# A change to a kernel

A Trainium2 kernel in raw Bass. Each change is traced through the code before it is run; then its result is given, and at the end why.

## The inputs

From the reference program:

~~~python
D_MODEL = 1024
BATCH = 1
SEQ = 512
DEPTH = 2
N_A_LAYERS = DEPTH // 2
N_B_LAYERS = DEPTH - N_A_LAYERS
SSM_GROUP = 16
SSM_GROUPS = D_MODEL // SSM_GROUP
SSM_STATE = 64
SSM_CHUNK = 128
DT_MIN = 1e-3
DT_MAX = 1e-1
HEAD_DIM = 64
N_HEADS = D_MODEL // HEAD_DIM
N_KV_HEADS = N_HEADS // 4
GQA_GROUP = N_HEADS // N_KV_HEADS
WINDOW = 128
ATTN_BLOCK = 128
ROPE_THETA = 500000.0
ROT_DIM = HEAD_DIM // 4
D_FF = 4 * D_MODEL
PLE_DIM = 256
RMS_EPS = 1e-6
NEG_INF = -1e30
RET_HEADS = 8
RET_DK = 64
RET_DV = 128
RET_CHUNK = 128
CONV_W = 1024
CONV_K = 3
MLA_HEADS = 8
MLA_NOPE = 128
MLA_ROPE = 64
MLA_DV = 128
Q_LORA = 384
KV_LORA = 256
ROPE_BASE = 10000.0
EPS = 1e-6
N_EVEN = (DEPTH + 1) // 2
N_ODD = DEPTH // 2
RET_QK = RET_HEADS * RET_DK
RET_V = RET_HEADS * RET_DV
EVEN_SPLITS = (RET_QK, RET_QK, RET_V, RET_V, CONV_W, CONV_W, CONV_W, CONV_W)
EVEN_IN = sum(EVEN_SPLITS)
EVEN_MIX = RET_V + CONV_W
MLA_QK = MLA_NOPE + MLA_ROPE
MLA_V = MLA_HEADS * MLA_DV
def setup_inputs(seed=0):
    out = dict(first_inputs(seed))
    for name, value in second_inputs(seed + 1).items():
        if name != "x":
            out[name + "_2"] = value
    return out
def setup_inputs(seed=0):
    import zlib
    import numpy as np
    out = dict(_drawn_inputs(seed))
    spreads = {}
    factors = {'norm_mix': 3.442,
     'ssm_lambda_re': 8.0,
     'kv_norm': 5.161,
     'attn_sinks': 3.323,
     'norm_ple': 8.0,
     'post_norm_2': 2.852,
     'even_conv_b_2': 8.0,
     'ret_gn_2': 5.016,
     'q_a_norm_2': 8.0,
     'kv_a_norm_2': 4.708}
    for name, (base, spread) in spreads.items():
        noise = np.random.default_rng([zlib.crc32(name.encode()), seed]).standard_normal(out[name].shape)
        drawn = base * np.exp(spread * noise) if base else spread * noise
        out[name] = __import__('jax').numpy.asarray(drawn.astype(out[name].dtype))
    for name, factor in factors.items():
        out[name] = (out[name] * factor).astype(out[name].dtype)
    return out
~~~

## The kernel

This version passes the check below. Parts that the changes do not touch are left out, as marked.

~~~python
from contextlib import ExitStack
import numpy as np
import concourse.bass as bass
from concourse import mybir
F32 = mybir.dt.float32
FR = mybir.dt.float32r
I32 = mybir.dt.int32
ALU = mybir.AluOpType
ACT = mybir.ActivationFunctionType
AX_X = mybir.AxisListType.X
P = 128
TOK = 512
D = 1024
KT = D // P
# ... lines 15 to 27 left out
HD, NKV, GQA, WIN = 64, 4, 4, 128
# ... lines 29 to 67 left out
GC = {}
_c = 0
for _name, _n in [("mix1", 8), ("kvn", 8), ("mlp0", 8), ("mlp1", 8), ("ple0", 8), ("ple1", 8), ("fin", 8), ("pre0", 8), ("pre1", 8),
                  ("post0", 8), ("post1", 8), ("gn", 8), ("qa", 3), ("kva", 2), ("cw", 24), ("cb", 8), ("sink", 16)]:
    GC[_name] = slice(_c, _c + _n)
    _c += _n
NGC = _c
# ... lines 75 to 77 left out
PI_B = float(np.float32(np.round((TWO_PI - PI_A) * 2**20) / 2**20))
PI_C = float(TWO_PI - PI_A - PI_B)
# ... lines 80 to 85 left out
    def link(self, ins):
        ins.then_inc(self.sem, 1)
        self.n += 1
        self.eng.wait_ge(self.sem, self.now())
    def each(self, i, per):
        self.at, self.first = (i, per), self.n
    def done(self, count):
        assert self.n - self.first == self.at[1], (self.n - self.first, self.at[1])
        self.n, self.at = self.first + self.at[1] * count, None
def program(nc, a):
    with ExitStack() as top:
        def sem(name):
            return top.enter_context(nc.semaphore(name))
        def area(stack, name, shape, dt=F32):
            return stack.enter_context(nc.sbuf_tensor(name, shape, dt))
        ps = top.enter_context(nc.psum_tensor("ps", [P, 8, 512], F32))
        NRM, SX, SY, SZ = 4, 5, 6, 7
        QB = (SZ, NRM)
        raw = area(top, "raw", [P, RING, D])
        cst = area(top, "cst", [P, NCC])
        gp = area(top, "gp", [P, NGC])
        with ExitStack() as s5:
            Wc = area(s5, "Wc", [P, GR, NC])
            Wsn = area(s5, "Wsn", [P, GR, NC])
            pEr = area(s5, "pEr", [P, ST, GR])
            pEi = area(s5, "pEi", [P, ST, GR])
            sEi = area(s5, "sEi", [P, ST, GR])
            area(s5, "pad_e", [P, 2 * GR * GH - 3 * ST * GR])
            E = area(s5, "E", [P, 2, SG, P])
            bt = area(s5, "bt", [P, W8])
            vsw, zsw = (area(s5, n, [P, 512])[:, :] for n in ("vsw", "zsw"))
            vsb = area(s5, "vsb", [P, 512])
            zz = area(s5, "zz", [P, 4, 512])
            z1, z2, z3 = (zz[:, k, :] for k in range(3))
            dec = zz[:, 3, :].rearrange("p (g c) -> p g c", g=SG)
            yt = zz[:, :, :].rearrange("p (s b) (t g h) -> p s (b t) g h", s=2, g=SG, h=GH)
            T = area(s5, "T", [P, 2, ST * GH, GR // 2])
            S = area(s5, "S", [P, GR, NC])
            u = area(s5, "u", [P, GR, NC])
            gch = area(s5, "gch", [P, GR])
            bB = area(s5, "bB", [P, 2, GR * GH])
            ET = area(s5, "ET", [P, SG, P])
            d16 = area(s5, "d16", [GH, D])
            tab = area(s5, "tab", [P, 26, GR])
            bC = area(s5, "bC", [P, 2, GR * GH])
            pwr = area(s5, "pwr", [P, ST + 1, GR])
            pwi = area(s5, "pwi", [P, ST + 1, GR])
            kst = area(s5, "kst", [P, 2, GH, GR // 2])
            blk = area(s5, "blk", [P, P])
            ssum = area(s5, "ssum", [P, 3, NC])
            lam = area(s5, "lam", [P, 3, GR])
            G = area(s5, "G", [P, 2, SG, P])
            diag = G[0:GH, 0, :, :].rearrange("p g n -> p (g n)")
        main = top.enter_context(ExitStack())
        whi = area(main, "whi", [P, RING, D], FR)
        wlo = area(main, "wlo", [P, RING, D], FR)
        with ExitStack() as p0:
            X = {"P": tuple(area(p0, "P" + part, [P, 2, TOK], FR) for part in "hl")}
        h = area(main, "h", [P, KT, TOK])
        rcos = area(main, "rcos", [P, TOK])
        rsin = area(main, "rsin", [P, TOK])
        ev = area(main, "ev", [P, 2, TOK])
        sg = area(main, "sg", [P, TOK])
        sq = area(main, "sq", [P, TOK])
        acc = area(main, "acc", [P, TOK])
        std = area(main, "std", [P, TOK])
        rstd = area(main, "rstd", [P, TOK])
        cols = area(main, "cols", [P, 64])
        def pair(stack, name, tiles=KT):
            X[name] = (area(stack, name + "h", [P, tiles, TOK], FR), area(stack, name + "l", [P, tiles, TOK], FR))
        pair(main, "A")
        with ExitStack() as st:
            pair(st, "C")
            with ExitStack() as st2:
                pair(st2, "B")
                ple = area(st2, "ple", [P, KT, TOK])
            with ExitStack() as st2:
                q1 = area(st2, "q1", [P, 8, TOK])
                k1 = area(st2, "k1", [P, 2, TOK + P])
                kv1 = area(st2, "kv1", [P, 4, TOK])
# ... lines 166 to 171 stand in the diff
                q2 = area(st2, "q2", [P, 4, TOK])
                k2 = area(st2, "k2", [P, 4, TOK])
                v2 = area(st2, "v2", [P, NB, D])
                sgr = area(st2, "sgr", [P, KT, TOK])
                cu = area(st2, "cu", [P, TOK + 2])
                cy = area(st2, "cy", [P, TOK])
            with ExitStack() as st2:
                ybuf = area(st2, "ybuf", [P, KT, TOK])
        with ExitStack() as st2:
            area(st2, "pad_c", [P, 2 * KT * TOK])
            area(st2, "pad_b", [P, 3 * KT * TOK + 1048])
            rmask = area(st2, "rmask", [P, RH, P])
            xi = area(st2, "xi", [P, 4, P])
        with ExitStack() as st2:
            area(st2, "pad_c2", [P, 2 * KT * TOK])
            area(st2, "pad_b2", [P, 3 * KT * TOK + 1048])
            part = area(st2, "part", [P, 2, TOK])
        with ExitStack() as st:
            qn = area(st, "qn", [P, MH, TOK])
            kn = area(st, "kn", [P, MH, TOK])
            qr = area(st, "qr", [P, 4, TOK])
            krz = area(st, "krz", [P, 2, TOK])
            kr = krz[:, 0, :]
            v3 = area(st, "v3", [P, NB, D])
            cm = area(st, "cm", [P, TOK])
            sm3 = area(st, "sm3", [P, SLOTS, TOK])
            with ExitStack() as st2:
                pair(st2, "L", 5)
            with ExitStack() as st2:
                sg3 = area(st2, "sg3", [P, KT, TOK])
        ybuf3 = sg3
        raw_in = [sem(f"raw_in{r}") for r in range(RING)]
        hi_ready = sem("hi_ready")
        lo_ready = sem("lo_ready")
        seg_done = sem("seg_done")
        evac = sem("evac")
        x_hi = sem("x_hi")
        x_lo = sem("x_lo")
        to_act = sem("to_act")
        to_dve = sem("to_dve")
        ssq_ready = sem("ssq_ready")
        sq_used = sem("sq_used")
        sq_made = sem("sq_made")
        hsq_made = sem("hsq_made")
        nrm_ps = sem("nrm_ps")
        nrm_std = sem("nrm_std")
        last_sq, tok_rc, nrm_bc = sem("last_sq"), sem("tok_rc"), sem("nrm_bc")
        acc_add = sem("acc_add")
        rope_ps = sem("rope_ps")
        part_zero = sem("part_zero")
        rope_done = sem("rope_done")
        part_in = [sem("part_in0"), sem("part_in1")]
        vt_ps = sem("vt_ps")
        vt_done = sem("vt_done")
        silu_done = sem("silu_done")
        dve_ch, act_ch = sem("dve_ch"), sem("act_ch")
        in_cst, in_lam, in_bc, in_x, in_d = sem("in_cst"), sem("in_lam"), sem("in_bc"), sem("in_x"), sem("in_d")
        in_h, in_p, in_pos, in_k = sem("in_h"), sem("in_p"), sem("in_pos"), sem("in_k")
        in_a1, in_rt, in_cm = sem("in_a1"), sem("in_rt"), sem("in_cm")
        fin, out_sem = sem("fin"), sem("out_sem")
        tabs, ang, sq_x, ss_x, ss_ps, std_x, u_ready = (sem(n) for n in ("tabs", "ang", "sq_x", "ss_x", "ss_ps", "std_x", "u_ready"))
        c_ready = sem("c_ready")
        u_gain, turns, w_ready = sem("u_gain"), sem("turns"), sem("w_ready")
        e_ready, e_used, et_ps, et_sb, v_ps, v_sb, vp, d_ready, z_ready, zp, s_ready = (
            sem(n) for n in ("e_ready", "e_used", "et_ps", "et_sb", "v_ps", "v_sb", "vp", "d_ready", "z_ready", "zp", "s_ready"))
        k_out = sem("k_out")
        kst_ready, t_zero, g_ready, y_ps, yg_ready, yt_ps = (sem(n) for n in ("kst_ready", "t_zero", "g_ready", "y_ps", "yg_ready", "yt_ps"))
        toep = [sem("toep0"), sem("toep1")]
        sc_ps, sc_out, p_ready, pt_ps, pt_ready, o_ps, o_out = (sem(n) for n in ("sc_ps", "sc_out", "p_ready", "pt_ps", "pt_ready", "o_ps", "o_out"))
        rc_ready = sem("rc_ready")
        rk_ps, rs_ps, rk_sb, rs_sb, rkv_ps, rpv, r_ps, r_out = (
            sem(n) for n in ("rk_ps", "rs_ps", "rk_sb", "rs_sb", "rkv_ps", "rpv", "r_ps", "r_out"))
        def C(name):
            return cst[:, CC[name]]
        def gain(name, m):
            return gp[:, GC[name].start + m:GC[name].start + m + 1]
        eps = C("eps")
        M8 = 20
        U1 = 8 * 2 * 2
        PAIRS = U1 // 2
        U3 = MH * NB
        MSCALE = float(MN + MR) ** -0.5
        LAT_K = {"qb": 3, "kvb": 2}
        p_raw = tab[:, M8 - 16:M8, :].rearrange("p (k a) c -> p k (a c)", k=2)
        squares = (sq, cy)
        def over(x, axis, n):
            x = x.unsqueeze(axis)
            shape = list(x.shape)
            shape[axis] = n
            return x.to_broadcast(shape)
        def by_group(x):
            return x.rearrange("p (g h) -> p g h", h=GH)
        def matrices(eng, ch, out, tr, pw, pi, first, x, z, gs, op):
            def pws(p):
                return over(p[:, first:first + ST, gs].rearrange("p r g -> p g r"), 3, GH)
            def mat(x):
                return over(x[:, gs, :], 2, ST)
            def cols4(x):
                return x.rearrange("p (g r h) -> p g r h", r=ST, h=GH)
            eng.tensor_tensor(cols4(out), pws(pw), mat(x), ALU.mult)
# ... lines 272 to 286 left out
        def stats(un, k):
            return cols[:, 8 * (un % SLOTS1) + 2 * k:8 * (un % SLOTS1) + 2 * k + 2]
        def pair_stats(pair, k):
            s0 = 2 * pair % SLOTS1
            return cols[:, 8 * s0:8 * (s0 + 2)].rearrange("p (s k) -> p s k", s=2)[:, :, 2 * k:2 * k + 2]
        MX, NG, SUM, RC = range(4)
# ... lines 293 to 298 left out
        def _(sp):
            sp.dma_start(lam[:, :, :], a["lam"]).then_inc(in_lam, 16)
            sp.dma_start(cst[:, :], a["cst"]).then_inc(in_cst, 16)
            sp.dma_start(gp[:, :], a["gp"]).then_inc(in_cst, 16)
# ... lines 303 to 401 left out
                nc.gpsimd.tensor_tensor(X["P"][1][:, k, :], p_raw[:, k, :], X["P"][0][:, k, :].bitcast(F32), ALU.subtract).then_inc(x_lo, 1)
# ... lines 403 to 409 left out
        def _(act):
# ... lines 411 to 433 left out
            def high(dst, m, src, scale=None):
                if scale is None:
                    nc.scalar.activation(X[dst][0][:, m, :], src, ACT.Copy).then_inc(x_hi, 1)
                else:
                    nc.scalar.activation(X[dst][0][:, m, :], src, ACT.Copy, scale=scale).then_inc(x_hi, 1)
                xs[0] += 1
            def root(n, bias=eps):
                nrm[0] += 1
                act.wait_ge(nrm_ps, nrm[0])
                nc.scalar.activation(std[:, :], ps[:, NRM, :], ACT.Sqrt, bias=bias, scale=1.0 / n).then_inc(nrm_std, 1)
# ... lines 444 to 450 left out
            nc.scalar.activation(tab[:, 8, :], tab[:, 7, :], ACT.Sin, bias=C("halfpi"), scale=-1.0).then_inc(tabs, 1)
# ... lines 452 to 455 left out
            def gains(sl):
                for g in range(sl * SG, (sl + 1) * SG):
                    last = nc.scalar.activation(u[:, g, :], u[:, g, :], ACT.Copy, scale=gch[:, g:g + 1])
                last.then_inc(u_gain, 1)
            def rotations(q):
                gs = slice(q * GQ, (q + 1) * GQ)
                act.wait_ge(turns, q + 1)
                nc.scalar.activation(Wsn[:, gs, :], Wc[:, gs, :], ACT.Sin, scale=C("turn"))
                ch.link(nc.scalar.activation(Wc[:, gs, :], Wc[:, gs, :], ACT.Abs))
                nc.scalar.activation(Wc[:, gs, :], Wc[:, gs, :], ACT.Sin, bias=C("halfpi"), scale=-2 * PI_IN).then_inc(w_ready, 1)
# ... lines 466 to 468 left out
            nc.scalar.activation(ssum[:, 1, :], ssum[:, 0, :], ACT.Sqrt, bias=eps, scale=1.0 / D).then_inc(std_x, 1)
            gains(2)
            for sl in range(NSL):
# ... lines 472 to 486 left out
                nc.scalar.copy(dec[:, :, 1:NC], over(tab[:, M8, sl * SG:(sl + 1) * SG], 2, NC - 1)).then_inc(d_ready, 1)
# ... lines 488 to 530 left out
            nc.scalar.activation(rsin[:, :], rsin[:, :], ACT.Sin, scale=C("half"))
            answer(nc.scalar.activation(rcos[:, :], rcos[:, :], ACT.Sin, bias=C("halfpi"), scale=-1.0))
# ... lines 533 to 564 left out
            def gate(layer):
                ahead(f"gate{layer}", 0)
                root(D)
                for m in range(KT):
# ... lines 569 to 578 left out
                    else:
                        high("C", m, h[:, m, :], finpre[:, m:m + 1])
                        answer(nc.scalar.activation(cy[:, :], h[:, m, :], ACT.Square, scale=gain("fin", m)))
# ... lines 582 to 603 left out
            def exp1(pair):
                asked()
                for un in (2 * pair, 2 * pair + 1):
                    for n in range(2):
                        last = nc.scalar.activation(sm1[:, un % SLOTS1, n, :], sm1[:, un % SLOTS1, n, :], ACT.Exp, bias=stats(un, NG)[:, n:n + 1],
                                                    scale=float(HD) ** -0.5, accum_out=stats(un, SUM)[:, n:n + 1])
                answer(last)
            def norm1(pair):
                un = 2 * pair
                act.wait_ge(rc_ready, pair + 1)
                for n in range(2):
                    last = nc.scalar.activation(sm1[:, un % SLOTS1, n, 0:256], sm1[:, un % SLOTS1, n, 0:256], ACT.Copy, scale=stats(un, RC)[:, n:n + 1])
# ... lines 616 to 650 left out
            nc.scalar.activation(sq[:, :], ps[:, SX, :], ACT.Sqrt, bias=eps, scale=1.0 / D).then_inc(nrm_std, 1)
# ... lines 652 to 668 left out
            for t in range(8):
# ... lines 670 to 679 left out
                answer(nc.scalar.activation(cy[:, :], cu[:, 0:TOK], ACT.Identity, bias=gain("cb", t), scale=gain("cw", t)))
# ... lines 681 to 692 left out
            def post(name, ends):
# ... lines 694 to 704 left out
                nc.scalar.activation(tok_std, ps[:, SZ, 0:NB], ACT.Sqrt, bias=eps, scale=1.0 / D).then_inc(nrm_std, 1)
# ... lines 706 to 730 left out
            def exp3(un):
                n, q0 = (un % NB + 1) * P, 8 * (un % SLOTS)
                asked()
                answer(nc.scalar.activation(sm3[:, un % SLOTS, 0:n], sm3[:, un % SLOTS, 0:n], ACT.Exp, bias=cols[:, q0 + 1:q0 + 2],
                                            scale=MSCALE, accum_out=cols[:, q0 + 2:q0 + 3]))
# ... lines 736 to 759 left out
        def _(pe):
# ... lines 761 to 941 left out
            def scores1(pair):
                m = pair // 2
                pe.wait_ge(rope_done, 3 + m)
                if pair:
                    pe.wait_ge(sc_out, pair)
# ... lines 947 to 990 left out
            for pair in range(PAIRS):
# ... lines 992 to 1006 left out
                for un in (2 * pair, 2 * pair + 1):
                    for k in range(4):
                        last = nc.tensor.transpose(ps[:, 2 + un % 2, k * P:(k + 1) * P], sm1[:, un % SLOTS1, k // 2, k % 2 * P:(k % 2 + 1) * P], C("ident"))
# ... lines 1010 to 1131 left out
            def scores3(un):
                hh, n = un // NB, un % NB
                pe.wait_ge(rope_done, 19 + hh // 2 + 1)
                if un >= 2:
                    pe.wait_ge(sc_out, PAIRS + un - 1)
# ... lines 1137 to 1166 left out
        def _(dve):
# ... lines 1168 to 1180 left out
            def reduce_angle(x, k):
                ch.link(V.tensor_scalar(k, x, 1.0 / TWO_PI, ROUND, ALU.mult, ALU.add))
                ch.link(V.tensor_scalar(k, k, ROUND, None, ALU.subtract))
                for part in (PI_A, PI_B, PI_C):
                    ch.link(V.scalar_tensor_tensor(x, k, -part, x, ALU.mult, ALU.add))
# ... lines 1186 to 1193 left out
            V.tensor_tensor(den, t1, t2, ALU.add)
# ... lines 1195 to 1198 left out
            ch.link(V.tensor_tensor(cr, t1, t2, ALU.add))
# ... lines 1200 to 1205 left out
            ch.link(V.tensor_scalar(t1, th, ST / TWO_PI, ROUND, ALU.mult, ALU.add))
            ch.link(V.scalar_tensor_tensor(tn, t1, ROUND, tn, ALU.subtract, ALU.subtract))
            def cmul(o_r, o_i, a_r, a_i, b_r, b_i, s1, s2):
# ... lines 1209 to 1213 left out
                ch.link(V.tensor_tensor(o_i, s1, s2, ALU.add))
# ... lines 1215 to 1219 left out
            while m < ST:
                ab_r, ab_i = (over(pw[:, m, :], 1, m) for pw in (pwr, pwi))
# ... lines 1222 to 1225 left out
            cmul(pEr[:, :, :], pEi[:, :, :], pwr[:, 0:ST, :], pwi[:, 0:ST, :], over(cr, 1, ST), over(ci, 1, ST), s1, s2)
# ... lines 1227 to 1230 left out
            def turn_angles(q):
                gs = slice(q * GQ, (q + 1) * GQ)
                ch.link(V.tensor_tensor(Wc[:, gs, :], over(tn[:, gs], 2, NC), over(C("chunk"), 1, GQ), ALU.mult))
                ch.link(V.tensor_scalar(Wsn[:, gs, :], Wc[:, gs, :], ROUND, None, ALU.add))
# ... lines 1235 to 1239 left out
            def scan(sl):
# ... lines 1241 to 1246 left out
                ch.link(V.tensor_tensor(z1[:, :], z1[:, :], z2[:, :], ALU.add))
                dve.wait_ge(d_ready, sl + 1)
                V.tensor_tensor_scan(z2[:, :], dec[:, :, :].rearrange("p g c -> p (g c)"), z1[:, :], 0.0, ALU.mult, ALU.add).then_inc(z_ready, 1)
# ... lines 1250 to 1257 left out
            def inputs(sl):
# ... lines 1259 to 1264 left out
                matrices(V, ch, E[:, sl % 2, :, :].rearrange("p g n -> p (g n)"), bt[:, :], pEr, sEi, 0, b1, b2, gs, ALU.add).then_inc(e_ready, 1)
# ... lines 1266 to 1273 left out
            def scaled_inputs(sl):
                gs = slice(sl * SG, (sl + 1) * SG)
                dve.wait_ge(u_gain, sl + 1)
                V.tensor_tensor(u[:, gs, :], u[:, gs, :], over(ssum[:, 2, :], 1, SG), ALU.mult).then_inc(u_ready, 1)
            inputs(0)
            dve.wait_ge(ss_ps, 1)
            V.tensor_reduce(ssum[:, 0, :], ps[:, NRM, :].rearrange("p (g c) -> p c g", c=NC), AX_X, ALU.add).then_inc(ss_x, 1)
# ... lines 1281 to 1292 left out
            for sl in range(NSL):
                if sl in (NSL // 2, NSL - 1):
                    b = int(sl == NSL - 1)
                    dve.wait_ge(k_out, b + 1)
                    V.tensor_tensor(kst[0:GH, b, :, :], kst[0:GH, b, :, :], skip[:, b, :, :], ALU.add).then_inc(kst_ready, 1)
# ... lines 1298 to 1328 left out
            def add_square(last):
                dve.wait_ge(acc_add, adds[0])
                V.tensor_tensor(acc[:, :], acc[:, :], sq[:, :], ALU.add).then_inc(ssq_ready if last else acc_add, 1)
# ... lines 1332 to 1339 left out
            def rotate(n, src, dst, cos, sin, s1, s2):
# ... lines 1341 to 1343 left out
                V.tensor_tensor(dst, s1, s2, ALU.add).then_inc(rope_done, 1)
            def rotate_by(n, src, dst, part_bank, cos, sin, s1, s2):
# ... lines 1346 to 1348 left out
                V.tensor_tensor(dst, s1, s2, ALU.add).then_inc(rope_done, 1)
# ... lines 1350 to 1375 left out
            answered()
            start_sum()
            for m in range(KT + 1):
                if m == 0:
                    dve.wait_ge(in_h, 32)
                if m:
                    low("A", m - 1, h[:, m - 1, :], gain("mlp0", m - 1))
                    answered()
                    add_square(m == KT)
                if m < KT:
                    answered()
                    out_ready("glu", 2 * m + 1)
                    V.tensor_tensor(ev[:, 0, :], bank("glu", 2 * m + 1), sg[:, :], ALU.mult).then_inc(evac, 2)
                if m < KT:
                    dve.wait_ge(evac, OUT0["glu"] + 2 * m + 2)
                    ask(V.tensor_tensor(h[:, m, :], h[:, m, :], ev[:, 0, :], ALU.add))
                    dve.wait_ge(to_act, asks[0])
            def mlp(layer):
                root()
                for kind, c in (("up", 0), ("up", 1), ("down", 0), ("up", 2), ("down", 1), ("up", 3), ("down", 2), ("down", 3)):
                    name = f"{kind}{layer}_{c}"
                    if kind == "up":
                        x = X[HIDDEN[layer][c % 2]]
                        with dve.Fori(0, 8 // RING) as i:
                            for j in range(RING):
                                o = RING * i + j
                                dve.wait_ge(seg_done, SEG0[name] + o + 1)
                                V.scalar_tensor_tensor(ev[:, 0, :], bank(name, j), 0.0, rstd[:, :], ALU.max, ALU.mult).then_inc(evac, 1)
                                dve.wait_ge(x_hi, xs[0] + o + 1)
                                V.tensor_tensor(x[1][:, o, :], sg[:, :], x[0][:, o, :].bitcast(F32), ALU.subtract).then_inc(x_lo, 1)
                        xs[0] += 8
                    elif c < CHUNKS - 1:
                        with dve.Fori(0, 8 // RING) as i:
                            for j in range(RING):
                                o = RING * i + j
                                dve.wait_ge(seg_done, SEG0[name] + o + 1)
                                V.tensor_tensor(h[:, o, :], bank(name, j), h[:, o, :], ALU.add).then_inc(evac, 1)
                    else:
                        dve.wait_ge(evac, OUT0[name])
                        start_sum()
                        for m in range(KT):
                            out_ready(name, m)
                            V.tensor_tensor(h[:, m, :], bank(name, m), h[:, m, :], ALU.add).then_inc(evac, 1)
                            dve.wait_ge(evac, OUT0[name] + m + 1)
                            low("B", m, h[:, m, :], gain(f"ple{layer}", m))
                            answered()
                            add_square(m == KT - 1)
            def gate(layer):
                name = f"gate{layer}"
                if layer == 1:
                    V.memset(eps2, EPS * EPS)
                    ch.link(V.tensor_tensor(finpre, gp[:, GC["fin"]], gp[:, GC["pre0"]], ALU.mult))
                root()
                start_sum()
                if layer == 1:
                    ch.link(V.memset(acc2, 0.0))
                def finish(m):
                    if layer == 0:
                        low("A", m, h[:, m, :], gain("kvn", m))
                        answered()
                        add_square(m == KT - 1)
                    else:
                        low("C", m, h[:, m, :], finpre[:, m:m + 1])
                        answered()
                        ch.link(V.tensor_tensor(acc2, acc2, cy[:, :], ALU.add))
                for m in range(KT + 1):
                    if m < KT:
                        scaled(name, m, ev[:, 0, :])
                    if m:
                        finish(m - 1)
                    if m < KT:
                        answered()
                        ch.link(V.tensor_tensor(ev[:, 1, :], sg[:, :], ple[:, m, :], ALU.mult))
                        ask(V.tensor_tensor(h[:, m, :], h[:, m, :], ev[:, 1, :], ALU.add))
                        dve.wait_ge(to_act, asks[0])
            V.memset(part[:, :, :], 0.0).then_inc(part_zero, 1)
            mlp(0)
            gate(0)
            for m in range(KT):
                low("C", m, h[:, m, :], gain("mix1", m))
# ... lines 1456 to 1461 stand in the diff
            dve.wait_ge(evac, OUT0["q"] + 1)
            dve.wait_ge(in_a1, 32)
            rc, rs = rope1[:, 0, :], rope1[:, 1, :]
            for j in range(2):
                rotate_by(j, kv1[:, j, :], k1[:, j, P:], ps[:, SX + j, :], rc, rs, ev[:, 0, :], ev[:, 1, :])
                dve.wait_ge(rope_done, j + 1)
            def rotate_q(m):
                rotate(2 + m, q1[:, m, :], q1[:, m, :], rc, rs, ev[:, 0, :], ev[:, 1, :])
            def masked_max(pair):
                s0, g0 = 2 * pair % SLOTS1, GC["sink"].start + pair // 2 * 2
# ... lines 1472 to 1480 stand in the diff
                un = 2 * pair + 1
                V.reciprocal(pair_stats(pair, RC), pair_stats(pair, SUM)).then_inc(rc_ready, 1)
                dve.wait_ge(rc_ready, pair + 1)
                for n in range(2):
                    last = V.tensor_scalar(sm1[:, un % SLOTS1, n, 0:256], sm1[:, un % SLOTS1, n, 0:256], stats(un, RC)[:, n:n + 1], None, ALU.mult)
                last.then_inc(p_ready, 1)
            rotate_by(2, q1[:, 0, :], q1[:, 0, :], ps[:, SZ, :], rc, rs, ev[:, 0, :], ev[:, 1, :])
            scaled("q", 1, q1[:, 1, :], at=NRM)
            masked_max(0)
            dve.wait_ge(evac, OUT0["q"] + 2)
            rotate_q(1)
            masked_max(1)
            for pair in range(PAIRS):
                m = (pair + 3) // 2
                if pair % 2 == 1 and m < KT:
                    scaled("q", m, q1[:, m, :], at=QB[m % 2])
                reciprocals(pair)
                if pair + 2 < PAIRS:
                    if pair:
                        dve.wait_ge(pt_ps, 2 * pair)
                    masked_max(pair + 2)
                if pair % 2 == 1 and m < KT:
                    dve.wait_ge(rope_done, 2 + m)
                    dve.wait_ge(evac, OUT0["q"] + m + 1)
                    rotate_q(m)
                if pair % 2 == 1 and pair >= 3:
                    low("A", m - 3, ps[:, SX + (m - 3) % 2, :])
            low("A", KT - 1, ps[:, SX + (KT - 1) % 2, :])
            dve.wait_ge(in_p, 48)
            for k in range(2):
                low("C", k, (sq, acc)[k][:, :])
            dve.wait_ge(x_lo, xs[0])
            start_sum()
            for m in range(KT):
                out_ready("wo", m)
                V.tensor_tensor(h[:, m, :], bank("wo", m) if m >= 2 else ps[:, QB[m], :], h[:, m, :], ALU.add).then_inc(evac, 1)
                dve.wait_ge(evac, OUT0["wo"] + m + 1)
                low("B", m, h[:, m, :], gain("mlp1", m))
                answered()
                add_square(m == KT - 1)
            for o in range(8):
                out_ready("proj1", o)
                V.tensor_copy(ple[:, o, :], bank("proj1", o)).then_inc(evac, 1)
            mlp(1)
            gate(1)
            dve.wait_ge(acc_add, adds[0])
            for m in range(KT):
                dve.wait_ge(hsq_made, m + 1)
                ch.link(V.tensor_tensor(acc[:, :], acc[:, :], hsq[:, m, :], ALU.add))
            V.scalar_tensor_tensor(acc2, acc[:, :], EPS, acc2, ALU.mult, ALU.add).then_inc(ssq_ready, 2)
            root()
            nrm[0] += 1
            def rotate_qk(m):
                qk = (q2 if m < 4 else k2)[:, m % 4, :]
                dve.wait_ge(evac, OUT0["even"] + m + 1)
                if m:
                    dve.wait_ge(rope_done, 10 + m)
                rotate(10 + m, qk, qk, rcos[:, :], rsin[:, :], acc[:, :], cy[:, :])
            for o in range(8):
                scaled("even", o, (q2 if o < 4 else k2)[:, o % 4, :])
                if o == 1:
                    dve.wait_ge(nrm_std, nrm[0])
                    ch.link(V.reciprocal(sgr[:, KT - 1, :], sq[:, :]))
                if o >= 2:
                    rotate_qk(o - 2)
            V.memset(cu[:, 0:2], 0.0)
            for m in range(8):
                if m >= 2:
                    dve.wait_ge(vt_ps, 2 + m - 1)
                scaled("even", 8 + m, ev[:, m % 2, :])
                if m < 2:
                    rotate_qk(6 + m)
                last = V.scalar_tensor_tensor(h[:, m, :], h[:, m, :], gain("fin", m), sgr[:, KT - 1, :], ALU.mult, ALU.mult)
            ch.link(last)
            for m in range(8):
                if m < 2:
                    dve.wait_ge(vt_ps, 2 + 7 + m)
                else:
                    dve.wait_ge(silu_done, m - 1)
                scaled("even", 16 + m, ev[:, m % 2, :])
# ... lines 1561 to 1565 left out
            def masked_scores(jp, b):
# ... lines 1567 to 1569 left out
                V.tensor_tensor(by_chunk(ev[:, 1, :]), by_chunk(ps[:, (SZ, SY)[b], :]), over(rmask[:, hh, :], 1, NB), ALU.mult).then_inc(rs_sb, 1)
            def decayed(jp):
# ... lines 1572 to 1578 left out
                V.tensor_tensor(by_chunk(q2[:, jp, :]), by_chunk(q2[:, jp, :]), over(xi[:, jp, :], 1, NB), ALU.mult)
                masked_scores(jp, 0)
            def states(jp):
# ... lines 1582 to 1584 left out
                for n in range(2, NB):
                    last = V.scalar_tensor_tensor(acc[:, n * P:(n + 1) * P], acc[:, (n - 1) * P:n * P], gam,
                                                  ps[:, SX, (n - 1) * P:n * P], ALU.mult, ALU.add)
# ... lines 1588 to 1597 left out
            for k in range(8):
# ... lines 1599 to 1610 left out
                ch.link(V.scalar_tensor_tensor(cy[:, :], cu[:, 1:TOK + 1], gain("cw", 8 + k), cy[:, :], ALU.mult, ALU.add))
                ch.link(V.scalar_tensor_tensor(cy[:, :], cu[:, 2:TOK + 2], gain("cw", 16 + k), cy[:, :], ALU.mult, ALU.add))
# ... lines 1613 to 1627 left out
            def post(name, buf, g, ends):
# ... lines 1629 to 1644 left out
                for m in range(KT + 1):
                    if m < KT:
# ... lines 1647 to 1651 left out
                        last = V.tensor_tensor(h[:, m, :], h[:, m, :], ev[:, m % 2, :], ALU.add)
# ... lines 1653 to 1663 left out
            for m in range(5):
# ... lines 1665 to 1671 left out
                if m == 1:
# ... lines 1673 to 1675 left out
                    for b in range(2):
                        r, z = slice(64 * b, 64 * b + 64), slice(64 - 64 * b, 128 - 64 * b)
                        V.memset(krz[z, b, :], 0.0)
                        last = V.tensor_tensor(krz[r, b, :], ev[r, 0, :], ev[r, 1, :], ALU.add)
                    last.then_inc(rope_done, 1)
            V.tensor_tensor(acc[:, :], sq[:, :], ev[:, 0, :], ALU.add).then_inc(ssq_ready, 1)
# ... lines 1682 to 1700 left out
            def masked_max3(un):
                n, q0 = (un % NB + 1) * P, 8 * (un % SLOTS)
                dve.wait_ge(sc_ps, PAIRS + un + 1)
                V.tensor_tensor(sm3[:, un % SLOTS, 0:n], ps[:, un % 2, 0:n], cm[:, TOK - n:TOK], ALU.add).then_inc(sc_out, 1)
                dve.wait_ge(sc_out, PAIRS + un + 1)
                ch.link(V.tensor_reduce(cols[:, q0:q0 + 1], sm3[:, un % SLOTS, 0:n], AX_X, ALU.max))
# ... lines 1707 to 1785 left out
def layouts(v):
    consts, diag = constants()
    heads = [(2 * j + b) * GQA + g for j in range(2) for g in range(GQA) for b in range(2)]
    hc = (np.array(heads)[:, None] * HD + np.arange(HD)[None, :]).ravel()
# ... lines 1790 to 1820 left out
    gpack = np.concatenate([cols(g[n]) if n != "sink" else np.broadcast_to(v["attn_sinks"][0][heads][None, :], (P, 16)) for n in GC], 1)
# ... lines 1822 to 1830 left out
    return consts | {
        "w": np.concatenate([w[n] for n, _, _ in PHASES]), "gp": gpack, "lam": lam, "bc": bcp, "d16": d16,
# ... lines 1833 to 1849 left out
~~~

## The check

Each version is built for the chip and then run in the instruction-level simulator with its race detector on. The run must end, and the outputs must be finite and agree with the reference within bounds. A version can fail by a data race, a semaphore race, a deadlock, NaN or inf, wrong values, a read of memory that it has not written, or a refusal by the build. The simulator fills memory that was never written with NaN and refuses most reads of bytes that still belong to an earlier tile.

## Change 1, to the kernel above

~~~diff
--- before.py
+++ after.py
@@ -166,6 +166,7 @@
                 v1 = area(st2, "v1", [P, NB, 256])
                 rope1 = area(st2, "rope1", [P, 2, TOK])
                 msk1 = area(st2, "msk1", [P, 3, 256])
+                sink8 = area(st2, "sink8", [P, 2 * KT])
                 sm1 = area(st2, "sm1", [P, SLOTS1, 2, 257])
                 pt1 = kv1[:, 0:2, :]
             with ExitStack() as st2:
@@ -1456,6 +1457,7 @@
             root()
             dve.wait_ge(seg_done, SEG0["kv"])
             V.memset(k1[:, :, 0:P], 0.0)
+            V.tensor_scalar(sink8[:, :], gp[:, GC["sink"]], float(HD) ** 0.5, None, ALU.mult)
             for o in range(4):
                 scaled("kv", o, kv1[:, o, :])
             scaled("q", 0, q1[:, 0, :])
@@ -1472,9 +1474,11 @@
                 msk = msk1[:, 0:2, :] if pair % 2 == 0 else msk1[:, 1:3, :]
                 V.tensor_scalar(sm1[:, s0:s0 + 2, :, 256], over(gp[:, g0:g0 + 2], 2, 2), float(HD) ** 0.5, None, ALU.mult)
                 dve.wait_ge(sc_ps, pair + 1)
-                V.tensor_tensor(sm1[:, s0:s0 + 2, :, 0:256], ps[:, 0:2, :].rearrange("p b (n k) -> p b n k", n=2), over(msk, 1, 2), ALU.add).then_inc(sc_out, 1)
+                for b in range(2):
+                    for n in range(2):
+                        last = V.tensor_tensor_reduce(out=sm1[:, s0 + b, n, 0:256], in0=ps[:, b, n * 256:(n + 1) * 256], in1=msk[:, n, :], scale=1.0, scalar=sink8[:, 2 * (pair // 2) + b:2 * (pair // 2) + b + 1], op0=ALU.add, op1=ALU.max, accum_out=stats(2 * pair + b, MX)[:, n:n + 1])
+                last.then_inc(sc_out, 1)
                 dve.wait_ge(sc_out, pair + 1)
-                ch.link(V.tensor_reduce(pair_stats(pair, MX), sm1[:, s0:s0 + 2, :, :], AX_X, ALU.max))
                 ask(V.tensor_scalar(pair_stats(pair, NG), pair_stats(pair, MX), -float(HD) ** -0.5, None, ALU.mult))
             def reciprocals(pair):
                 answered()
~~~

### Trace

1. The diff, hunk by hunk.
   - Hunk 1 adds `sink8`, [P, 16] F32 (64 bytes per partition), between `msk1` and `sm1`, so `sm1` moves up 64 bytes.
   - Hunk 2 adds an unlinked DVE `tensor_scalar` filling `sink8` from the `sink` columns of `gp`.
   - Hunk 3 replaces one two-bank add and one 257-wide max by four `tensor_tensor_reduce`. These read PSUM banks 0 and 1 and `msk`, and write `sm1` columns 0:256 and the MX stats. The last one carries `sc_out`; the linked reduce goes away.

2. Is `sink8` complete before its first read? Its write is followed on DVE by the `scaled` calls, and then `dve.wait_ge(evac, OUT0["q"] + 1)` waits on a later DVE result. `rotate_by` adds `rope_done` waits before `masked_max(0)`. The gap holds many DVE instructions and completion waits, so the pointer scalar is not read stale.

3. Are the indices right? `GC["sink"]` is 16 wide. The old code used `g0 = start + pair // 2 * 2` plus b. The new column is `2 * (pair // 2) + b`: pair 0 gives 0, 1; pair 7 gives 6, 7; pair 15 gives 14, 15. These match.

4. Is the maximum the same? The reduction starts at sink·8 and folds 256 masked scores by max, as the old 257-wide reduce did with column 256. Column 256 is still written, for the exponential. in0 is the only PSUM tensor, and in1, scalar and accum_out are in SBUF, so one PSUM input is kept.

5. Is NG's read of MX ordered after the four accumulators? `last.then_inc(sc_out, 1)` is on the fourth, and `dve.wait_ge(sc_out, pair + 1)` precedes NG. There is one increment per pair, so the counts hold, and PE gets banks 0 and 1 back after all four reads. The removed `ch.link` took its own increment and wait with it.

6. Does the 64-byte shift of `sm1` reach anything? Scopes opened after an exit reuse the same base. After `A`, one scope holds `C` (2·8·512 = 8192 words) and then the attention buffers. Another has `pad_c2` (8192 words), `pad_b2` (3·8·512 + 1048 = 13336 words) and then `part`. Thus `part` starts 13336 words after the start of `q1`. `rmask` starts there too.

7. How long is the attention area? `SLOTS1` is in omitted lines, but the printed waits bound it. `masked_max(pair + 2)` runs after `pt_ps >= 2 * pair`, which frees pairs through pair − 1, hence at least six slots. Eight would give 14352 words, already past 13336. With six, `sm1` is 6·2·257 = 3084 words. Before: q1 4096 + k1 1280 + kv1 2048 + v1 1024 + rope1 1024 + msk1 768 + sm1 3084 = 13324, within 13336 by 12 words (48 bytes); rounding to 32 bytes gives 13328. After: 13340. The last four words cross into `part`.

8. Which bytes cross? Slot 5, n = 1, columns 253 to 256 of `sm1` now coincide with `part[:, 0, 0:4]`. Slot 5 is used by un = 5, 11, 17, 23, 29, that is pairs 2, 5, 8, 11, 14.

9. Is `part` live then? `V.memset(part[:, :, :], 0.0)` runs before `mlp(0)`, well ahead of attention. `rotate_q` calls `rotate`, which unlike `rotate_by` is given no partner bank. With `part_in0` and `part_in1`, the evident source is the two halves of `part` filled by DMA. The body of `rotate` and the DMA code are left out. With n = 2 + m, even n such as `rotate_q(2)` (n = 4) would use half 0.

10. A middle trip: loop pair 0 runs `masked_max(2)`, writing slot 5. Loop pair 1 runs `scaled("q", 2, ...)`, whose `evac` permits the DMA of swapped rows into half 0, then `rotate_q(2)`. Meanwhile ACT's `exp1(2)` rewrites slot 5 for both n, and PE later transposes its columns 0:256. Does a wait order the DMA against ACT or PE there? The printed rotation waits concern q and `rope_done`; slot waits concern `pt_ps`. None printed links the two, because the buffers were disjoint. Tokens 0 to 3 of the partner and the last keys of a probability row share bytes.

11. Weighing: the arithmetic, operands and semaphore counts of the new reduce hold. The placement fault is met first: `sm1` growing into `part` should show as unordered accesses between the DMA filling `part` and DVE, ACT or PE on slot 5. Wrong values would be the secondary effect. The forecast is a data race.

Verdict before the run: it fails with a data race (chance of passing: 10 in 100).

### Result

The version failed with a data race.

~~~text
RaceCondition: Single-core race (core 0)
READ(sm1) without proper synchronization with prior op WRITE(part) that updates part_in0 to 16, but this READ only waited on part_in0 >= 0. The prior op is SDMA packets on HWDGE queue of SP (qSPDynamicHW) engines 0,1,2,3,4,5,6,7 (#162 on engine 0).
Prior Instruction I-222 :  SP DMACopy wait:S[evac]>=103 out=[dt.float32@part_set:[[1024, 8], [1, 512]]] in=[dt.float32@q1_set+33792:[[4096, 8], [1, 512]]] queue=qSPDynamicHW mode=Copy oob_is_err=True cce_op=AluOpType.bypass single_packet=False ant_dge_precooked=False  update:S[part_in0]+=16
Current Instruction I-1484 : ACT Activation out=[dt.float32@sm1_set+2827:[[3084, 128], [1, 257]], dt.float32@cols_set+45:[[64, 128], [1, 1]]] in=[dt.float32@sm1_set+2827:[[3084, 128], [1, 257]], dt.float32@cols_set+43:[[64, 128], [1, 1]], 0.125, 0] func=ActivationFunctionType.Exp  update:S[to_dve]++1
~~~

## Trying a fix

Steps 7, 8 and 10 found this fault. The stride 3084 confirms six slots; offset 2827 is slot 5, n = 1, whose last words reach `part`. ACT's `Exp` meets the SP copy raising `part_in0`. The sink must occupy no new words; `sm1` column 256 already holds it.

~~~diff
--- before.py
+++ after.py
@@ -167,5 +167,4 @@
                 rope1 = area(st2, "rope1", [P, 2, TOK])
                 msk1 = area(st2, "msk1", [P, 3, 256])
-                sink8 = area(st2, "sink8", [P, 2 * KT])
                 sm1 = area(st2, "sm1", [P, SLOTS1, 2, 257])
                 pt1 = kv1[:, 0:2, :]
@@ -1458,5 +1457,4 @@
             dve.wait_ge(seg_done, SEG0["kv"])
             V.memset(k1[:, :, 0:P], 0.0)
-            V.tensor_scalar(sink8[:, :], gp[:, GC["sink"]], float(HD) ** 0.5, None, ALU.mult)
             for o in range(4):
                 scaled("kv", o, kv1[:, o, :])
@@ -1473,9 +1471,9 @@
                 s0, g0 = 2 * pair % SLOTS1, GC["sink"].start + pair // 2 * 2
                 msk = msk1[:, 0:2, :] if pair % 2 == 0 else msk1[:, 1:3, :]
-                V.tensor_scalar(sm1[:, s0:s0 + 2, :, 256], over(gp[:, g0:g0 + 2], 2, 2), float(HD) ** 0.5, None, ALU.mult)
+                ch.link(V.tensor_scalar(sm1[:, s0:s0 + 2, :, 256], over(gp[:, g0:g0 + 2], 2, 2), float(HD) ** 0.5, None, ALU.mult))
                 dve.wait_ge(sc_ps, pair + 1)
                 for b in range(2):
                     for n in range(2):
-                        last = V.tensor_tensor_reduce(out=sm1[:, s0 + b, n, 0:256], in0=ps[:, b, n * 256:(n + 1) * 256], in1=msk[:, n, :], scale=1.0, scalar=sink8[:, 2 * (pair // 2) + b:2 * (pair // 2) + b + 1], op0=ALU.add, op1=ALU.max, accum_out=stats(2 * pair + b, MX)[:, n:n + 1])
+                        last = V.tensor_tensor_reduce(out=sm1[:, s0 + b, n, 0:256], in0=ps[:, b, n * 256:(n + 1) * 256], in1=msk[:, n, :], scale=1.0, scalar=sm1[:, s0 + b, n, 256:257], op0=ALU.add, op1=ALU.max, accum_out=stats(2 * pair + b, MX)[:, n:n + 1])
                 last.then_inc(sc_out, 1)
                 dve.wait_ge(sc_out, pair + 1)
~~~

Without `sink8`, `sm1` returns to its old base and ends 12 words before `part`. Each reduction starts from column 256, outside its output 0:256, and the new link orders that column's write before the read. The link replaces the one that the change removed, outside any `Fori`, so its count stays consistent. The remaining risk is the reduction itself, whose values the failed run never compared with the reference. A pass is likely. Chance of passing: 85 in 100.

The patched version passed the check.

The run confirms the patched version in the simulator; it was not run on a chip. The patch cures the overlap and keeps the fused reduction, giving up the separate sink table. The added link orders the new read of column 256; no run tested it alone. "The sink must occupy no new words" is too strong: words clear of `part` and of other live buffers would also serve.

## Why change 1 failed

The rule comes from the code and the message: names in different scopes may share bytes, and where they do, their uses must be ordered unless both only read; between the SP copy and ACT here that takes a wait. Before the change, 12 spare words kept the DMA and the exponential apart, with no wait between them. The Trainium skill's architecture page calls unsynchronised access to one memory a real hazard, so a chip would be exposed too (not run).

The trace in hindsight. The forecast was right. Steps 7 and 8 decided it, and they hold.

Steps 7, 9 and 10 worked around left-out lines. The six slots inferred from `pt_ps` and the DMA into half 0 of `part` that step 9 called evident were both borne out by the message. The patched version, which keeps the new reduction, settles that the build and the check accept it.

To carry over. When a buffer is added inside a scope whose bytes other scopes reuse through hand-sized pads, add up the words of both scopes and compare the new end with the start of whatever is live at the same time, even for 64 bytes.
